# A change to a kernel

A Trainium2 kernel in raw Bass. Each change is traced through the code before it is run; then its result is given, and at the end why.

## The inputs

From the reference program:

~~~python
D_MODEL = 1024
BATCH = 1
SEQ = 256
DEPTH = 2
N_MEM = 256
N_MIXERS = 2
N_CONV_LAYERS = (DEPTH + 1) // 2
N_NSA_LAYERS = DEPTH // 2
CONV_WIDTH = 3
NSA_HEADS = 16
NSA_HEAD_DIM = D_MODEL // NSA_HEADS
NSA_KV_GROUPS = 4
NSA_HPG = NSA_HEADS // NSA_KV_GROUPS
CMP_BLOCK = 32
CMP_STRIDE = 16
CMP_HIDDEN = 2 * NSA_HEAD_DIM
SEL_BLOCK = 64
SEL_TOPK = 16
SEL_FORCE = 1.0e4
WINDOW = 512
Q_BLOCK = 128
XATTN_HEADS = 4
XATTN_HEAD_DIM = 128
XATTN_WIDTH = XATTN_HEADS * XATTN_HEAD_DIM
MIX_WIDTH = D_MODEL + XATTN_WIDTH
CONV_IN_WIDTH = 3 * D_MODEL + XATTN_WIDTH
NSA_IN_WIDTH = (NSA_HEADS * NSA_HEAD_DIM + 6 * NSA_KV_GROUPS * NSA_HEAD_DIM
                + 3 * NSA_HEADS + XATTN_WIDTH)
FFN_HIDDEN = ((8 * D_MODEL + 3 * 256 - 1) // (3 * 256)) * 256
REL_BUCKETS = 32
REL_MAX_DIST = 128
RMS_EPS = 1e-6
NEG = -1e30
kernel_name = "hybrid_shortconv_nsa_interleaved"
_drawn_inputs = setup_inputs
def setup_inputs(seed: int = 0) -> dict:
    key = jax.random.key(seed)
    ks = jax.random.split(key, 24)
    nrm = lambda k, shape, fan_in: jax.random.normal(k, shape, jnp.float32) * (fan_in ** -0.5)
    gain = lambda k, shape: 1.0 + 0.1 * jax.random.normal(k, shape, jnp.float32)
    return {
        "x": jax.random.normal(ks[0], (BATCH, SEQ, D_MODEL), jnp.float32),
        "mem": jax.random.normal(ks[1], (BATCH, N_MEM, D_MODEL), jnp.float32),
        "norm_mix_g": gain(ks[2], (DEPTH, D_MODEL)),
        "norm_mem_g": gain(ks[3], (DEPTH, D_MODEL)),
        "norm_ffn_g": gain(ks[4], (DEPTH, D_MODEL)),
        "norm_final_g": gain(ks[5], (D_MODEL,)),
        "w_in_conv": nrm(ks[6], (N_CONV_LAYERS, D_MODEL, CONV_IN_WIDTH), D_MODEL),
        "conv_w": nrm(ks[7], (N_CONV_LAYERS, CONV_WIDTH, D_MODEL), CONV_WIDTH),
        "w_in_nsa": nrm(ks[8], (N_NSA_LAYERS, D_MODEL, NSA_IN_WIDTH), D_MODEL),
        "cmp_pos_k": 0.1 * jax.random.normal(ks[9], (N_NSA_LAYERS, CMP_BLOCK, NSA_HEAD_DIM), jnp.float32),
        "cmp_w1_k": nrm(ks[10], (N_NSA_LAYERS, CMP_BLOCK * NSA_HEAD_DIM, CMP_HIDDEN), CMP_BLOCK * NSA_HEAD_DIM),
        "cmp_w2_k": nrm(ks[11], (N_NSA_LAYERS, CMP_HIDDEN, NSA_HEAD_DIM), CMP_HIDDEN),
        "cmp_pos_v": 0.1 * jax.random.normal(ks[12], (N_NSA_LAYERS, CMP_BLOCK, NSA_HEAD_DIM), jnp.float32),
        "cmp_w1_v": nrm(ks[13], (N_NSA_LAYERS, CMP_BLOCK * NSA_HEAD_DIM, CMP_HIDDEN), CMP_BLOCK * NSA_HEAD_DIM),
        "cmp_w2_v": nrm(ks[14], (N_NSA_LAYERS, CMP_HIDDEN, NSA_HEAD_DIM), CMP_HIDDEN),
        "rel_bias": 0.5 * jax.random.normal(ks[15], (REL_BUCKETS, NSA_HEADS), jnp.float32),
        "w_mem_kv": nrm(ks[16], (DEPTH, D_MODEL, 2 * XATTN_WIDTH), D_MODEL),
        "w_out": nrm(ks[17], (DEPTH, MIX_WIDTH, D_MODEL), MIX_WIDTH),
        "w_ffn_in": nrm(ks[18], (DEPTH, D_MODEL, 2 * FFN_HIDDEN), D_MODEL),
        "w_ffn_out": nrm(ks[19], (DEPTH, FFN_HIDDEN, D_MODEL), FFN_HIDDEN),
    }
def setup_inputs(seed=0):
    import zlib
    import numpy as np
    out = dict(_drawn_inputs(seed))
    spreads = {}
    factors = {'norm_mem_g': 5.544,
     'cmp_pos_k': 64.0,
     'cmp_pos_v': 3.762,
     'cmp_w1_k': 4.014,
     'cmp_w2_k': 3.787,
     'rel_bias': 2.959}
    for name, (base, spread) in spreads.items():
        noise = np.random.default_rng([zlib.crc32(name.encode()), seed]).standard_normal(out[name].shape)
        drawn = base * np.exp(spread * noise) if base else spread * noise
        out[name] = __import__('jax').numpy.asarray(drawn.astype(out[name].dtype))
    for name, factor in factors.items():
        out[name] = (out[name] * factor).astype(out[name].dtype)
    return out
~~~

## The kernel

This version passes the check below. Parts that the changes do not touch are left out, as marked.

~~~python
from contextlib import ExitStack
import numpy as np
import concourse.bass as bass
from concourse import mybir
ALU = mybir.AluOpType
ACT = mybir.ActivationFunctionType
AX_X = mybir.AxisListType.X
F32 = mybir.dt.float32
F32R = mybir.dt.float32r
P = 128
D, S, M = 1024, 256, 256
KT = D // P
TT = S // P
XH = 4
H, G, HPG, DK = 16, 4, 4, 64
MIXT = (D + XH * P) // P
FT = 2816 // P
CB, CS = 32, 16
NC = (S - CB) // CS + 1
BUCKETS = 32
CHUNK = 8 * P
RING = 6
RAW = RING // 2
AHEAD = 5
EPS = 1e-6
NEG = -1e30
FFN_LOOPS = (FT - 4) // 2
CONSTS = 7
SMALL = 16 * 6
XSCALE = float(P) ** -0.5
# ... lines 31 to 38 stand in the diff
    TOTAL += _count
COUNT = dict(PARTS)
LAST_DOWN = [START["mem_k1"] + 2, START["ffn1"] + 3 * FT - 1]
KEY_CHUNKS = [[START["mem_k0"] + a for a in range(XH)], [START["mem_k1"] + a for a in (0, 1, 3, 4)]]
MEM_UNITS = [("mem", a, t) for a in range(XH) for t in range(TT)]
NSA_UNITS = [[("nsa", g, t, a) for t in range(TT) for a in range(HPG)] for g in range(G)]
UNITS = MEM_UNITS + NSA_UNITS[0] + NSA_UNITS[1] + MEM_UNITS + NSA_UNITS[2] + NSA_UNITS[3]
FIRST_UNIT = [0, len(MEM_UNITS), len(UNITS)]
DRAIN = 5
OUT_ORDER = [list(range(MIXT)), [0, 1, 2, 3, 8, 9, 10, 11, 4, 5, 6, 7]]
def halves(items, starts):
    return [(r + half, item + (half,)) for item, r in zip(items, starts) for half in range(2)]
def by_step(pairs):
    return {r: [item for at, item in pairs if at == r] for r, _ in pairs}
BESIDE = [
    by_step([(r, ("out", j, half)) for j, r in enumerate([*range(KT), 9, 11, 12]) for half in range(2)]),
    by_step([(1, ("cmp_scores", 0)), (3, ("cmp_turn", 0)), (13, ("cmp_scores", 1)), (15, ("cmp_turn", 1))]
            + halves([("tile", "kq1", j) for j in range(6)], range(0, 12, 2))
            + halves([("tile", "xq1", j) for j in range(XH)], range(12, 20, 2))
            + halves([("out", j) for j in range(10)], [*range(20, 36, 2), 37, 39])),
]
def steps_of(layer):
    first, end = FIRST_UNIT[layer], FIRST_UNIT[layer + 1]
    return [(n, BESIDE[layer].get(n - first, [])) for n in range(first, end + DRAIN)]
def is_unit(layer, n):
    return FIRST_UNIT[layer] <= n < FIRST_UNIT[layer + 1]
def makes_output(n):
    return UNITS[n][2] == TT - 1 if UNITS[n][0] == "mem" else UNITS[n][3] == HPG - 1
def outputs_before(n, kind=None):
    return sum(makes_output(m) and kind in (None, UNITS[m][0]) for m in range(n))
def values_through(n):
    return sum(UNITS[m][0] == "nsa" or makes_output(m) for m in range(n + 1))
def keys_of(n):
    return TT if UNITS[n][0] == "mem" else 2 * (UNITS[n][2] + 1)
def build(nc, stream, xT, memT, gains, conv_w, cmp_pos, cmp_w2, rel_bias, dist_fwd, ident, outT):
    table_dram = nc.dram_tensor("bias_by_distance", (H, 2 * S), F32, kind="Internal").ap()
    with ExitStack() as ctx:
        def sb(name, shape, dt=F32):
            return ctx.enter_context(nc.sbuf_tensor(name, shape, dt))
        def sem(name):
            return ctx.enter_context(nc.semaphore(name))
        raw = sb("raw", [P, RAW, CHUNK])
        w_hi = sb("w_hi", [P, RING, CHUNK], F32R)
        w_lo = sb("w_lo", [P, RING, CHUNK], F32R)
        h = sb("h", [P, KT, S])
        mem = sb("mem", [P, KT, M])
        n_hi = sb("n_hi", [P, KT, S], F32R)
        n_lo = sb("n_lo", [P, KT, S], F32R)
        mix_hi = sb("mix_hi", [P, MIXT, S], F32R)
        mix_lo = sb("mix_lo", [P, MIXT, S], F32R)
        m_hi, m_lo = mix_hi[:, 0:KT], mix_lo[:, 0:KT]
        sq_sum = sb("sq_sum", [P, 2, S])
        rms = sb("rms", [P, S])
        rstd = sb("rstd", [P, S])
        mem_rstd = sb("mem_rstd", [P, M])
        rstd_sq = sb("rstd_sq", [P, S])
        rcol = sb("rcol", [P, 3, TT])
        gain = sb("gain", [P, 7, KT])
        taps = sb("taps", [P, 3, KT])
        ones = sb("ones", [P, P])
        idt = sb("idt", [P, P])
# ... lines 100 to 103 left out
        bias_c = sb("bias_c", [P, TT, H, NC])
# ... lines 105 to 115 left out
        v_nat = sb("v_nat", [P, TT, 2, G, DK])
        gate = sb("gate", [P, TT, 3, H])
        c_sb = v_nat[:, 0].rearrange("p b g d -> p b (g d)")
        conv = v_nat[:, 1].rearrange("p b g d -> p b (g d)")
# ... lines 120 to 123 left out
        vc = sb("vc", [P, G, HPG * DK])
        lc = sb("lc", [P, H, NC])
        pc = sb("pc", [P, H, 32])
        pcT = sb("pcT", [P, G * TT, P])
        att = sb("att", [P, 3, 2, S])
        probT = sb("probT", [P, 2, 4, P])
        xprobT = sb("xprobT", [P, 2, TT, P])
# ... lines 131 to 138 left out
        bank = [ctx.enter_context(nc.psum_tensor(f"bank{i}", [P, 512], F32)) for i in range(8)]
# ... lines 140 to 168 left out
        rcol_copied = sem("rcol_copied")
        mk_copied = sem("mk_copied")
        tile_copied = sem("tile_copied")
        rows_copied = sem("rows_copied")
# ... lines 173 to 188 left out
        kvc_ready = sem("kvc_ready")
        kvc_copied = sem("kvc_copied")
# ... lines 191 to 199 left out
        exp_ready = sem("exp_ready")
# ... lines 201 to 215 left out
        def tile_target(part, j):
            if part.startswith("xq"):
                return xq[:, j], XSCALE
            if part == "q0":
# ... lines 220 to 279 left out
        def _(act):
# ... lines 281 to 286 left out
            def split_to(end):
                while split[0] < min(end, TOTAL):
                    c = split[0]
                    split_hi(c, c % RING, 16 * (c // RAW + 1), c >= RING)
                    split[0] += 1
# ... lines 292 to 296 left out
            def copy_rows(part, outs, banks, factor):
                split_to(START[part] + 4 + AHEAD)
                act.wait_ge(chunk_done, START[part] + 4)
                for t, out in enumerate(outs):
                    nc.scalar.mul(out, bank[banks[t]][:], rcol[:, factor, t:t + 1]).then_inc(rows_copied, 1)
            def columns(k, factor):
                act.wait_ge(rcol_ready, k)
                nc.scalar.copy(rcol[:, factor], bank[7][:, 0:TT]).then_inc(rcol_copied, 1)
            def gained(name):
                src, hi = (mem, m_hi) if name.startswith("mem") else (h, n_hi)
# ... lines 307 to 349 left out
            def copy_turned(n):
                u = UNITS[n]
                act.wait_ge(turned, n + 1)
                if u[0] == "mem":
# ... lines 354 to 356 left out
                    out, blocks = xprobT[:, :, u[2]], TT
# ... lines 358 to 370 left out
            def attention(layer):
                chunk = START["out0"] if layer == 0 else START["kq1"]
                for n, beside in steps_of(layer):
                    split_to(chunk + AHEAD)
# ... lines 375 to 385 left out
            def ffn(layer):
                base = START[f"ffn{layer}"]
                def gate_silu(f, parity):
                    act.wait_ge(gate_scaled, f + (layer * FT + 1))
                    nc.scalar.activation(silu[:, parity], silu[:, parity], ACT.Silu).then_inc(silu_ready, 1)
                def hidden_hi(f, parity):
                    act.wait_ge(hid_ready, f + (layer * FT + 1))
# ... lines 393 to 395 left out
                split_to(base + 1 + AHEAD)
                root(f"f{layer}")
                split_to(base + 2 + AHEAD)
                gate_silu(0, 0)
                hidden_hi(0, 0)
                split_to(base + 4 + AHEAD)
                gate_silu(1, 1)
                hidden_hi(1, 1)
                if layer == 0:
                    gained("mem1")
                split_to(base + 5 + AHEAD)
                with act.Fori(0, FFN_LOOPS) as i:
                    k = [0]
                    for j in (0, 1):
                        split_loop(i, k, 1)
                        gate_silu(i * 2 + (2 + j), j)
                        split_loop(i, k, 1)
                        hidden_hi(i * 2 + (2 + j), j)
                        split_loop(i, k, 1)
                split[0] += FFN_LOOPS * RING
                for f in (FT - 2, FT - 1):
                    split_to(base + 3 * f + 1 + AHEAD)
                    gate_silu(f, f % 2)
                    hidden_hi(f, f % 2)
                if layer == 0:
                    split_to(LAST_DOWN[0] + 1 + AHEAD)
            act.wait_ge(consts_set, 2)
            nc.scalar.activation(warm[:], eps[:], ACT.Sqrt)
            split_to(1)
            gained("mem0")
            split_to(2)
            square("mem0")
            split_to(3)
            gained("x0")
            split_to(4)
            root("mem0")
            split_to(6)
            square("x0")
            split_to(START["mem_v0"] + 3)
            columns(1, 0)
            split_to(START["conv"] + 3)
            root("x0")
            act.wait_ge(rcol_copied, 1)
            copy_rows("mem_v0", [mv[:, t] for t in range(TT)], (2, 3), 0)
            split_to(START["conv"] + AHEAD)
            with act.Fori(0, KT // 2) as i:
                k = [0]
                for j in (0, 1):
                    split_loop(i, k, 2)
                    act.wait_ge(chunk_done, i * RING + (START["conv"] + 3 * j + 2))
                    nc.scalar.copy(c_sb[:, j], bank[j][:, 0:S]).then_inc(c_copied, 1)
                    split_loop(i, k, 1)
                    act.wait_ge(tok_ready, i * 2 + (j + 1))
                    nc.scalar.copy(mix_hi[:, bass.ds(i * 2 + j, 1)], conv[:, j:j + 1]).then_inc(tok_hi, 1)
            split[0] += 3 * KT
            act.wait_ge(table_stored, 16)
            attention(0)
            split_to(START["ffn0"] + AHEAD)
            ffn(0)
            gained("x1")
            square("x1")
            split_to(START["cmp_k"] + AHEAD)
            root("x1")
            copy_rows("mem_v1", [mv[:, t] for t in range(TT)], (0, 1), 0)
            for kv, w1 in enumerate(("w1_k", "w1_v")):
                split_to(START[("cmp_k", "cmp_v")[kv]] + 2 + AHEAD)
# ... lines 462 to 481 stand in the diff
            nc.scalar.activation(warm[:], eps[:], ACT.Sqrt)
            square("end")
            for m in range(KT):
                nc.scalar.mul(mem[:, m], h[:, m], gain[:, NORMS.index("end"), m:m + 1]).then_inc(out_gained, 1)
                if m == 3:
                    root("end")
        @block.vector
        def _(dve):
            split = [0]
            steps = [0]
            def link(ins):
                steps[0] += 1
                ins.then_inc(dve_step, 1)
                dve.wait_ge(dve_step, steps[0])
            def split_lo(c, slot):
                dve.wait_ge(hi_ready, c + 1)
                nc.vector.tensor_tensor(w_lo[:, slot], raw[:, slot % RAW], f32(w_hi[:, slot]), ALU.subtract)\
                    .then_inc(lo_ready, 1)
            def split_to(end):
                while split[0] < min(end, TOTAL):
                    split_lo(split[0], split[0] % RING)
                    split[0] += 1
            def split_loop(i, k, count):
                for _ in range(count):
                    c = split[0] + k[0]
                    split_lo(i * RING + c, c % RING)
                    k[0] += 1
            his = [0]
            residuals = [0]
            def add_residual(done, b):
                if b < 3:
                    dve.wait_ge(bank_done, residuals[0] // 4 * 3 + b + 1)
                else:
                    dve.wait_ge(chunk_done, done)
                hh = h[:, 2 * b:2 * b + 2]
                nc.vector.tensor_tensor(hh, bank[b][:].rearrange("p (m s) -> p m s", m=2), hh, ALU.add)\
                    .then_inc(residual_added, 1)
                residuals[0] += 1
            def gained_lo(name, m):
                src, hi, lo = (mem, m_hi, m_lo) if name.startswith("mem") else (h, n_hi, n_lo)
                dve.wait_ge(gain_loaded, 16)
                if name == "x0":
                    dve.wait_ge(x_loaded, 16)
                elif not name.startswith("mem"):
                    dve.wait_ge(residual_added, KT // 2 * (SUMMED.index(name) - 2) + m // 2 + 1)
                dve.wait_ge(n_hi_ready, his[0] + 1)
                nc.vector.scalar_tensor_tensor(out=lo[:, m], in0=src[:, m],
                                               scalar=gain[:, NORMS.index(name), m:m + 1], in1=f32(hi[:, m]),
                                               op0=ALU.mult, op1=ALU.subtract).then_inc(n_lo_ready, 1)
                his[0] += 1
            def add_squares(name):
                k = SUMMED.index(name)
                dve.wait_ge(sq_ready, KT // 2 * k + 2)
                if k:
                    dve.wait_ge(sum_ready, k)
                nc.vector.tensor_tensor(sq_sum[:], sq[name][0][:], sq[name][1][:], ALU.add).then_inc(sq_added, 1)
                for m in (2, 3):
                    dve.wait_ge(sq_ready, KT // 2 * k + m + 1)
                    dve.wait_ge(sq_added, ADDS * k + m - 1)
                    nc.vector.tensor_tensor(sq_sum[:], sq_sum[:], sq[name][m][:], ALU.add).then_inc(sq_added, 1)
                dve.wait_ge(sq_added, ADDS * k + 3)
# ... lines 543 to 558 left out
            def copy_tile(c, out, scale, banks=(0, 1)):
                dve.wait_ge(chunk_done, c + 1)
                tile = bank[banks[tiles[0] % len(banks)]][:, 0:S]
                nc.vector.scalar_tensor_tensor(out=out, in0=tile, scalar=scale, in1=rstd[:],
                                               op0=ALU.mult, op1=ALU.mult).then_inc(tile_copied, 1)
                tiles[0] += 1
            def copy_tiles(part, first, end, banks=(0, 1)):
                for n in range(first, end):
                    split_to(START[part] + n + AHEAD)
                    copy_tile(START[part] + n, *tile_target(part, n), banks)
# ... lines 569 to 573 left out
            def largest(n):
# ... lines 575 to 581 left out
                keys, head = (u[2] + 1) * P, u[1] * HPG + u[3]
# ... lines 583 to 586 left out
            def scale(n):
# ... lines 588 to 594 left out
                keys, head = (u[2] + 1) * P, u[1] * HPG + u[3]
# ... lines 596 to 607 left out
            def compressed(pair):
# ... lines 609 to 612 left out
                heads = slice(2 * HPG * pair, 2 * HPG * (pair + 1))
                lcs = lc[:].rearrange("p (t o a) c -> p t o (a c)", t=TT, o=2)
                biases = bias_c[:, :, heads].rearrange("p t (o a) c -> p t o (a c)", o=2)
                for odd in range(2):
                    ins = nc.vector.tensor_tensor(lcs[:, :, odd], cmp_bank(odd)[:, 0:TT * HPG * NC].rearrange(
                        "p (t x) -> p t x", t=TT), biases[:, :, odd], ALU.add)
# ... lines 619 to 627 left out
                scaled = colc[:, 3].rearrange("p (t h) -> p t h", t=TT)
# ... lines 629 to 631 left out
            def attention(layer):
                chunk = START["out0"] if layer == 0 else START["kq1"]
                for n, beside in steps_of(layer):
# ... lines 635 to 638 left out
                    split_to(chunk + AHEAD)
# ... lines 640 to 652 left out
            def ffn(layer):
                base = START[f"ffn{layer}"]
                def scale_gate_up(f, parity, done):
                    dve.wait_ge(chunk_done, done)
                    if not (layer == 0 and isinstance(f, int) and f < 2):
                        dve.wait_ge(hid_lo_ready, f + (layer * FT - 1))
# ... lines 659 to 662 left out
                def hidden(f, parity):
                    count = f + (layer * FT + 1)
# ... lines 665 to 668 left out
                def hidden_lo(f, parity):
                    dve.wait_ge(hid_hi_ready, f + (layer * FT + 1))
# ... lines 671 to 673 left out
                residual_and_gain(START[f"out{layer}"] + MIXT, name)
                split_to(base + 1 + AHEAD)
                inverse(name)
                for f in (0, 1):
                    scale_gate_up(f, f, base + 2 + 2 * f)
                    split_to(base + 2 + 2 * f + AHEAD)
# ... lines 680 to 684 left out
                split_to(base + 5 + AHEAD)
# ... lines 686 to 696 left out
                for f in (FT - 2, FT - 1):
                    scale_gate_up(f, f % 2, base + 3 * f + 1)
                    split_to(base + 3 * f + 1 + AHEAD)
                    hidden(f, f % 2)
                    hidden_lo(f, f % 2)
                if layer == 0:
                    split_to(LAST_DOWN[0] + 1 + AHEAD)
# ... lines 704 to 724 left out
            split_to(START["conv"] + AHEAD)
# ... lines 726 to 729 left out
                done = [0]
                def chain(ins):
                    done[0] += 1
                    ins.then_inc(dve_step, 1)
                    dve.wait_ge(dve_step, i * per + (conv_steps + done[0]))
                for j in (0, 1):
                    ft = i * 2 + j
                    split_loop(i, k, 2)
                    dve.wait_ge(c_copied, ft + 1)
                    chain(nc.vector.tensor_tensor(vpad[:, j, 2:S + 2], bank[j][:, S:2 * S], c_sb[:, j], ALU.mult))
                    chain(nc.vector.tensor_tensor(vpad[:, j, 2:S + 2], vpad[:, j, 2:S + 2], rstd_sq[:], ALU.mult))
                    chain(nc.vector.tensor_scalar(conv[:, j], vpad[:, j, 0:S], taps[:, 0, bass.ds(ft, 1)], None, ALU.mult))
                    for tap in (1, 2):
                        chain(nc.vector.scalar_tensor_tensor(out=conv[:, j], in0=vpad[:, j, tap:tap + S],
                                                             scalar=taps[:, tap, bass.ds(ft, 1)], in1=conv[:, j],
                                                             op0=ALU.mult, op1=ALU.add))
                    chain(nc.vector.tensor_tensor(conv[:, j], conv[:, j], rstd[:], ALU.mult))
                    dve.wait_ge(chunk_done, i * RING + (START["conv"] + 3 * j + 3))
                    nc.vector.tensor_tensor(conv[:, j], bank[4 + j][:, 0:S], conv[:, j], ALU.mult).then_inc(tok_ready, 1)
                    split_loop(i, k, 1)
                    dve.wait_ge(tok_hi, ft + 1)
                    nc.vector.tensor_tensor(mix_lo[:, bass.ds(ft, 1)], conv[:, j:j + 1], f32(mix_hi[:, bass.ds(ft, 1)]),
                                            ALU.subtract).then_inc(tok_lo, 1)
                    dve.wait_ge(tok_lo, ft + 1)
                assert done[0] == per
            steps[0] += per * (KT // 2)
            split[0] += 3 * KT
            copy_tiles("xq0", 0, XH, (2, 3, 6, 7))
            attention(0)
            split_to(START["ffn0"] + AHEAD)
            ffn(0)
            split_to(KEY_CHUNKS[1][2] + 1 + AHEAD)
            memory_keys(1, 0)
            memory_keys(1, 1)
            split_to(START["cmp_k"] + AHEAD)
            inverse("x1")
            split_to(START["cmp_k"] + AHEAD)
            def blocks(kv, part):
                for pair in range(2):
                    dve.wait_ge(chunk_done, START[part] + pair + 1)
                    link(nc.vector.tensor_tensor(silu[:, pair], bank[2 + pair][:, 0:S], rstd[:], ALU.mult))
                    for gg in range(2):
                        for half in range(2):
                            src = silu[64 * gg:64 * gg + 64, pair, CS * half:CS * (half + NC)]
                            at = slice(64 * half, 64 * half + 64)
                            ins = nc.vector.tensor_tensor(
                                r_raw[at, :, (2 * pair + gg) * NC:(2 * pair + gg + 1) * NC],
                                src.rearrange("p (c l) -> p l c", l=CS),
                                pos[at, kv, :, None].to_broadcast([64, CS, NC]), ALU.add)
                ins.then_inc(blocks_ready, 1)
            def blocks_low(kv):
                dve.wait_ge(blocks_hi, kv + 1)
                nc.vector.tensor_tensor(r_split[:, :, 1], r_raw, f32(r_split[:, :, 0]), ALU.subtract).then_inc(blocks_lo, 1)
            def hidden_sum(kv, part):
                parts = bank[4][:, 0:2 * G * NC].rearrange("p (b x) -> p b x", b=2)
                dve.wait_ge(chunk_done, START[part] + 2)
                nc.vector.tensor_copy(hmid[:, kv], parts[:, 0]).then_inc(hmid_copied, 1)
                dve.wait_ge(hmid_copied, kv + 1)
                nc.vector.tensor_tensor(hmid[:, kv], hmid[:, kv], parts[:, 1], ALU.add).then_inc(hmid_summed, 1)
            split_to(START["cmp_k"] + 2 + AHEAD)
            blocks(0, "cmp_k")
# ... lines 791 to 796 stand in the diff
            dve.wait_ge(blocks_lo, 1)
            blocks(1, "cmp_v")
# ... lines 799 to 808 stand in the diff
            dve.wait_ge(kvc_ready, 2)
            for a in range(HPG):
                nc.vector.tensor_copy(vc[32 * a:32 * a + NC, :, a * DK:(a + 1) * DK],
                                      bank[5][0:NC, 0:G * DK].rearrange("p (g d) -> p g d", g=G))\
                    .then_inc(kvc_copied, 1)
            split_to(START["gates"] + 1 + AHEAD)
# ... lines 815 to 821 stand in the diff
                last = (t + 1) * P - CB
                blocks_seen = min(NC, last // CS + 1)
                stop = last - blocks_seen * CS
                ins = nc.vector.tensor_copy(bias_c[:, t, :, 0:blocks_seen],
                                            bias[:, :, last:(None if stop < 0 else stop):-CS])
            link(ins)
            attention(1)
            split_to(START["ffn1"] + AHEAD)
            ffn(1)
            inverse("end")
            for n in range(DVE_PAIRS):
                dve.wait_ge(out_gained, 2 * n + 2)
                out = mem[:, 2 * n:2 * n + 2]
                nc.vector.tensor_tensor(out, out, rstd[:, None].to_broadcast([P, 2, S]), ALU.mult).then_inc(out_ready, 1)
        @block.tensor
        def _(pe):
            def half_of(half):
                return range(KT) if half is None else range(half * KT // 2, (half + 1) * KT // 2)
            def three_passes(out, slot, cols, x_hi, x_lo, start, stop, **kw):
                nc.tensor.matmul(out, w_hi[:, slot, cols], x_hi, start=start, stop=False, **kw)
                nc.tensor.matmul(out, w_hi[:, slot, cols], x_lo, start=False, stop=False, **kw)
                return nc.tensor.matmul(out, w_lo[:, slot, cols], x_hi, start=False, stop=stop, **kw)
            def project(c, slot, out, x_hi, x_lo, normed=None, half=None):
                pe.wait_ge(lo_ready, c + 1)
                for kt in half_of(half):
                    if normed is not None:
                        pe.wait_ge(n_lo_ready, normed * KT + kt + 1)
                    ins = three_passes(out, slot, slice(kt * P, kt * P + P), x_hi[:, kt], x_lo[:, kt],
                                       kt == 0, kt == KT - 1)
                if half != 0:
                    ins.then_inc(chunk_done, 1)
            copied = [0]
            def project_tile(c, x_hi, x_lo, banks=(0, 1), half=None):
                if copied[0] >= len(banks):
                    pe.wait_ge(tile_copied, copied[0] - len(banks) + 1)
                project(c, c % RING, bank[banks[copied[0] % len(banks)]][:, 0:S], x_hi, x_lo, None, half)
                copied[0] += half != 0
            def project_tiles(part, x_hi, x_lo, banks=(0, 1)):
                for n in range(COUNT[part]):
                    project_tile(START[part] + n, x_hi, x_lo, banks)
            def project_rows(part, x_hi, x_lo, banks):
                for j in range(4):
                    c = START[part] + j
                    slot = c % RING
                    pe.wait_ge(lo_ready, c + 1)
                    for kt in (2 * j, 2 * j + 1):
                        cols = slice(kt % 2 * 512, kt % 2 * 512 + 512)
                        for t in range(TT):
                            at = slice(t * P, t * P + P)
                            out = bank[banks[t]][:]
                            nc.tensor.matmul(out, x_hi[:, kt, at], w_hi[:, slot, cols], start=kt == 0, stop=False)
                            nc.tensor.matmul(out, x_lo[:, kt, at], w_hi[:, slot, cols], start=False, stop=False)
                            ins = nc.tensor.matmul(out, x_hi[:, kt, at], w_lo[:, slot, cols],
                                                   start=False, stop=kt == KT - 1)
                    ins.then_inc(chunk_done, 1)
            squares = [0]
            def sum_squares():
                k = squares[0]
                pe.wait_ge(sq_added, ADDS * (k + 1))
                if k:
                    pe.wait_ge(rms_ready, k)
# ... lines 883 to 897 left out
            def scores(n):
# ... lines 899 to 901 left out
                if n < FIRST_UNIT[1]:
                    pe.wait_ge(tile_copied, u[1] + 1)
# ... lines 904 to 923 left out
            def values(n):
# ... lines 925 to 937 left out
                if a == 0:
                    pe.wait_ge(pcT_copied, g // 2 + 1)
                    for half in range(2):
                        nc.tensor.matmul(bank[7][:, half * P:half * P + P], vc[:, g, half * P:half * P + P],
                                         pcT[:, g * TT + t], start=half == 0, stop=False, skip_group_check=True)
                for br in range(2):
                    for kt in range(t + 1):
                        last = a == HPG - 1 and br == 1 and kt == t
                        ins = nc.tensor.matmul(bank[7][DK * (a % 2):DK * (a % 2) + DK, a // 2 * P:a // 2 * P + P],
                                               v_nat[:, kt, br, g], probT[:, n % 2, br * (t + 1) + kt],
                                               start=False, stop=last, skip_group_check=True)
                ins.then_inc(values_done, 1)
            def compressed_scores(pair):
                pe.wait_ge(kvc_copied, 1 + HPG)
                pe.wait_ge(rows_copied, 3 * TT)
                if pair:
                    pe.wait_ge(pcT_copied, pair)
                for odd in range(2):
                    for t in range(TT):
                        for a in range(HPG):
                            at, g = t * HPG + a, 2 * pair + odd
# ... lines 959 to 961 left out
            def compressed_turn(pair):
                pe.wait_ge(pc_ready, pair + 1)
                for k in range(2 * TT):
                    odd, t = divmod(k, TT)
                    at = (t * 2 + odd) * HPG
                    ins = nc.tensor.transpose(bank[2][:, k * P:k * P + P],
                                              pc[:, at:at + HPG].rearrange("p h c -> p (h c)"), idt[:])
                ins.then_inc(pcT_ready, 1)
            def mix_out(layer, j, half=None):
                c, kt = START[f"out{layer}"] + j, OUT_ORDER[layer][j]
                if j == 0:
                    pe.wait_ge(tile_copied, copied[0] if layer else 2)
                    pe.wait_ge(rows_copied, (3 if layer else 1) * TT)
# ... lines 975 to 980 left out
                accumulate(c, c % RING, mix_hi[:, kt], mix_lo[:, kt], j == 0, j == MIXT - 1, half)
            def attention(layer):
                chunk, outs = (START["out0"] if layer == 0 else START["kq1"]), 0
                for n, beside in steps_of(layer):
# ... lines 985 to 990 left out
                    for what, *which in beside:
                        if what == "tile":
                            project_tile(chunk, n_hi, n_lo, half=which[-1])
# ... lines 994 to 1003 left out
                for j in range(outs, MIXT):
                    mix_out(layer, j)
            def ffn(layer):
                base = START[f"ffn{layer}"]
                def gate_up(f, parity, c, slot, normed=None):
                    if not (layer == 0 and isinstance(f, int) and f < 2):
                        pe.wait_ge(up_scaled, f + (layer * FT - 1))
                    for j in range(2):
                        project(c + j, (slot + j) % RING, bank[4 + parity][:, j * S:j * S + S], n_hi, n_lo,
                                normed if j == 0 else None)
                def down(f, parity, c, slot, first=False, last=False):
                    pe.wait_ge(hid_lo_ready, f + (layer * FT + 1))
# ... lines 1016 to 1025 left out
                for f in (FT - 2, FT - 1):
# ... lines 1027 to 1029 left out
                if layer == 0:
                    pe.wait_ge(up_scaled, FT - 1)
                    memory_key(1, 0)
                    memory_key(1, 1)
                down(FT - 1, (FT - 1) % 2, LAST_DOWN[layer], LAST_DOWN[layer], last=True)
                if layer == 0:
                    pe.wait_ge(up_scaled, FT)
# ... lines 1037 to 1039 left out
            def columns(k, norm, source):
                pe.wait_ge(rstd_ready, SUMMED.index(norm) + 1)
                pe.wait_ge(rms_ready, SUMMED.index(norm) + 1)
                for t in range(TT):
                    ins = nc.tensor.matmul(bank[7][:, t:t + 1], source[:, t * P:t * P + P], idt[:, 0:1],
                                           start=True, stop=True)
                ins.then_inc(rcol_ready, 1)
            memory_key(0, 0, NORMS.index("mem0"))
            memory_key(0, 1)
            pe.wait_ge(consts_set, CONSTS)
            sum_squares()
            memory_key(0, 2)
            memory_key(0, 3)
            pe.wait_ge(small_loaded, SMALL)
            nc.tensor.matmul(bank[6][0:H, :], tab[:], fwd, start=True, stop=True).then_inc(table_ready, 1)
            columns(1, "mem0", mem_rstd)
            project_rows("mem_v0", m_hi, m_lo, (2, 3))
            pe.wait_ge(rcol_copied, 1)
            sum_squares()
            def conv_tile(j, c, slot, normed=None):
                project(c, slot % RING, bank[j][:, 0:S], n_hi, n_lo, normed)
                project(c + 1, (slot + 1) % RING, bank[j][:, S:2 * S], n_hi, n_lo)
                project(c + 2, (slot + 2) % RING, bank[4 + j][:, 0:S], n_hi, n_lo)
            pe.wait_ge(mk_copied, 2)
            base = START["conv"]
            for j in (0, 1):
                conv_tile(j, base + 3 * j, base + 3 * j, None if j else NORMS.index("x0"))
            with pe.Fori(1, KT // 2) as i:
                for j in (0, 1):
                    pe.wait_ge(tok_ready, i * 2 + (j - 1))
                    conv_tile(j, i * RING + (base + 3 * j), base + 3 * j)
            pe.wait_ge(rows_copied, TT)
            pe.wait_ge(table_copied, 1)
            pe.wait_ge(rms_ready, 2)
            project_tiles("xq0", n_hi, n_lo, (2, 3, 6, 7))
            pe.wait_ge(tok_ready, KT)
            attention(0)
            ffn(0)
            memory_key(1, 2)
            memory_key(1, 3)
            pe.wait_ge(residual_added, KT - 2)
            project_rows("mem_v1", m_hi, m_lo, (0, 1))
            pe.wait_ge(residual_added, KT)
            sum_squares()
            def raw_blocks(part, normed=None):
                for pair in range(2):
                    c = START[part] + pair
                    project(c, c % RING, bank[2 + pair][:, 0:S], n_hi, n_lo, None if pair else normed)
            def hidden(kv, part):
                pe.wait_ge(blocks_lo, kv + 1)
                for j in range(2):
                    c = START[part] + j
                    pe.wait_ge(lo_ready, c + 1)
                    for l in range(8):
                        ll = 8 * j + l
                        cols = slice(l * P, l * P + P)
                        nc.tensor.matmul(bank[4][:, 0:2 * G * NC], w_hi[:, c % RING, cols],
                                         r_split[:, ll].rearrange("p b x -> p (b x)"), start=ll == 0, stop=False,
                                         skip_group_check=True)
                        ins = nc.tensor.matmul(bank[4][:, 0:G * NC], w_lo[:, c % RING, cols], r_split[:, ll, 0],
                                               start=False, stop=ll == CS - 1, skip_group_check=True)
                    ins.then_inc(chunk_done, 1)
            raw_blocks("cmp_k", NORMS.index("x1"))
# ... lines 1103 to 1119 stand in the diff
                    cols = slice(kt * 3 * H, (kt + 1) * 3 * H)
                    nc.tensor.matmul(out, n_hi[:, kt, at], w_hi[:, c % RING, cols], start=kt == 0, stop=False)
                    nc.tensor.matmul(out, n_lo[:, kt, at], w_hi[:, c % RING, cols], start=False, stop=False)
                    ins = nc.tensor.matmul(out, n_hi[:, kt, at], w_lo[:, c % RING, cols], start=False, stop=kt == KT - 1)
            ins.then_inc(chunk_done, 1)
            pe.wait_ge(hmid_ready, 2)
            pe.wait_ge(kvc_copied, 1)
            for g in range(G):
                ins = nc.tensor.matmul(bank[5][0:NC, g * DK:(g + 1) * DK], hmid[:, 1, g * NC:(g + 1) * NC],
# ... lines 1129 to 1135 stand in the diff
            ffn(1)
            sum_squares()
def layout(x):
    def tiles(w):
        k, n = w.shape
        return w.reshape(k // P, P, n // P, P).transpose(2, 1, 0, 3).reshape(n // P, P, k)
    def rows(w):
        return w.reshape(4, 2, P, 512).transpose(0, 2, 1, 3).reshape(4, P, CHUNK)
    def by_input(w):
        return w.reshape(-1, P, CHUNK)
    conv, nsa = x["w_in_conv"][0], x["w_in_nsa"][0]
    kv0 = H * DK
    kvs = [nsa[:, kv0 + i * G * DK:kv0 + (i + 1) * G * DK] for i in range(6)]
    gates = nsa[:, kv0 + 6 * G * DK:kv0 + 6 * G * DK + 3 * H]
    q = nsa[:, :H * DK].reshape(D, G // 2, 2, HPG, DK).transpose(0, 1, 3, 2, 4).reshape(D, H * DK)
    gate_chunk = np.zeros((1, P, CHUNK), np.float32)
    gate_chunk[0, :, :KT * 3 * H] = gates.reshape(KT, P, 3 * H).transpose(1, 0, 2).reshape(P, KT * 3 * H)
    def w1(w):
        w = w.reshape(2, CS, DK, P).transpose(0, 2, 1, 3).reshape(P, 2, CHUNK)
        return w.transpose(1, 0, 2)
    def ffn(i):
        w = tiles(x["w_ffn_in"][i])
        gate, up, out = w[:FT], w[FT:], by_input(x["w_ffn_out"][i])
        parts = [gate[0], up[0]]
        for f in range(1, FT):
            parts += [gate[f], up[f], out[f - 1]]
        return np.stack(parts + [out[FT - 1]])
    b, c, u = (tiles(conv[:, i * D:(i + 1) * D]) for i in range(3))
    parts = {
        "conv": np.stack([c, u, b], 1).reshape(3 * KT, P, CHUNK),
        "xq0": tiles(conv[:, 3 * D:]), "xq1": tiles(nsa[:, -XH * P:]),
        "cmp_k": tiles(kvs[0]), "cmp_v": tiles(kvs[1]),
        "w1_k": w1(x["cmp_w1_k"][0]), "w1_v": w1(x["cmp_w1_v"][0]),
        "nat_v": rows(np.concatenate([kvs[3], kvs[5]], 1)), "gates": gate_chunk,
    }
    for i in range(2):
        parts[f"kq{i}"] = np.concatenate([tiles(kvs[2])[i:i + 1], tiles(kvs[4])[i:i + 1], tiles(q)[4 * i:4 * i + 4]])
        parts[f"mem_k{i}"] = tiles(x["w_mem_kv"][i][:, :XH * P])
        parts[f"mem_v{i}"] = rows(x["w_mem_kv"][i][:, XH * P:])
        parts[f"out{i}"] = by_input(x["w_out"][i])[OUT_ORDER[i]]
        parts[f"ffn{i}"] = ffn(i)
    parts["kq0"], parts["q0"] = parts["kq0"][:3], parts["kq0"][3:]
    parts["mem_k1"] = np.concatenate([parts["mem_k1"][:2], parts["ffn0"][-1:], parts["mem_k1"][2:]])
    parts["ffn0"] = parts["ffn0"][:-1]
    for name, count in PARTS:
        assert parts[name].shape == (count, P, CHUNK), name
    def features(a):
        return a.reshape(-1, KT, P).transpose(2, 1, 0)
    gains = np.stack([x["norm_mem_g"][0], x["norm_mix_g"][0], x["norm_ffn_g"][0],
                      x["norm_mem_g"][1], x["norm_mix_g"][1], x["norm_ffn_g"][1], x["norm_final_g"]])
    def positions(p):
        return p.reshape(2, CS, DK).transpose(0, 2, 1).reshape(P, CS)
    dist = np.arange(-DIST0, DIST0)
    near = BUCKETS // 2
    far = near + (np.log(np.maximum(dist, 1).astype(np.float32) / np.float32(near))
                  / np.float32(np.log(128 / near)) * (BUCKETS - near)).astype(np.int32)
    bucket = np.where(dist < 0, BUCKETS, np.where(dist < near, dist, np.minimum(far, BUCKETS - 1)))
    forward = (np.arange(BUCKETS + 1)[:, None] == bucket).astype(np.float32)
    return {
        "stream": np.concatenate([parts[name] for name, _ in PARTS]),
        "xT": features(x["x"][0]), "memT": features(x["mem"][0]),
# ... lines 1197 to 1215 left out
~~~

## The check

Each version is built for the chip and then run in the instruction-level simulator with its race detector on. The run must end, and the outputs must be finite and agree with the reference within bounds. A version can fail by a data race, a semaphore race, a deadlock, NaN or inf, wrong values, a read of memory that it has not written, or a refusal by the build. The simulator fills memory that was never written with NaN and refuses most reads of bytes that still belong to an earlier tile.

## Change 1, to the kernel above

~~~diff
--- before.py
+++ after.py
@@ -31,8 +31,8 @@
 SCALE = float(DK) ** -0.5
 DIST0 = S
 PARTS = [("mem_k0", 4), ("mem_v0", 4), ("conv", 3 * KT), ("xq0", 4), ("out0", MIXT), ("ffn0", 3 * FT - 1),
-         ("mem_k1", 5), ("mem_v1", 4), ("cmp_k", 2), ("kq0", 3), ("w1_k", 2), ("cmp_v", 2), ("q0", 3), ("w1_v", 2),
-         ("gates", 1), ("nat_v", 4), ("kq1", 6), ("xq1", 4), ("out1", MIXT), ("ffn1", 3 * FT)]
+         ("mem_k1", 5), ("mem_v1", 4), ("cmp_k", 2), ("kq0", 3), ("q0", 3), ("w1_k", 2), ("cmp_v", 2), ("nat_v", 4),
+         ("w1_v", 2), ("gates", 1), ("kq1", 6), ("xq1", 4), ("out1", MIXT), ("ffn1", 3 * FT)]
 START, TOTAL = {}, 0
 for _name, _count in PARTS:
     START[_name] = TOTAL
@@ -462,20 +462,21 @@
                 act.wait_ge(blocks_ready, kv + 1)
                 nc.scalar.copy(r_split[:, :, 0], r_raw).then_inc(blocks_hi, 1)
                 if kv == 0:
-                    split_to(START["w1_k"] + AHEAD)
+                    split_to(START["q0"] + AHEAD)
                     columns(2, 1)
                     nc.scalar.mul(rcol[:, 2], bank[7][:, 0:TT], -1.0).then_inc(rcol_copied, 1)
+                else:
+                    act.wait_ge(rcol_copied, 3)
+                    copy_rows("nat_v", [v_nat[:, t].rearrange("p b g d -> p (b g d)") for t in range(TT)], (0, 1), 1)
                 split_to(START[w1] + 2 + AHEAD)
                 act.wait_ge(hmid_summed, kv + 1)
                 nc.scalar.activation(hmid[:, kv], hmid[:, kv], ACT.Silu).then_inc(hmid_ready, 1)
             split_to(START["gates"] + 1 + AHEAD)
             act.wait_ge(chunk_done, START["gates"] + 1)
-            act.wait_ge(rcol_copied, 3)
             for t in range(TT):
                 ins = nc.scalar.activation(gate[:, t].rearrange("p b h -> p (b h)"),
                                            bank[6][:, t * 3 * H:(t + 1) * 3 * H], ACT.Exp, scale=rcol[:, 2, t:t + 1])
             ins.then_inc(gate_exp, 1)
-            copy_rows("nat_v", [v_nat[:, t].rearrange("p b g d -> p (b g d)") for t in range(TT)], (2, 3), 1)
             attention(1)
             split_to(START["ffn1"] + AHEAD)
             ffn(1)
@@ -791,6 +792,7 @@
             copy_tiles("kq0", 0, 1, (0, 1, 6))
             blocks_low(0)
             copy_tiles("kq0", 1, 3, (0, 1, 6))
+            copy_tiles("q0", 0, 3, (0, 1, 6))
             split_to(START["cmp_v"] + AHEAD)
             hidden_sum(0, "w1_k")
             split_to(START["cmp_v"] + 2 + AHEAD)
@@ -799,10 +801,8 @@
             dve.wait_ge(kvc_ready, 1)
             nc.vector.tensor_copy(kc[:], bank[5][:, 0:G * NC].rearrange("p (g c) -> p g c", g=G))\
                 .then_inc(kvc_copied, 1)
-            copy_tiles("q0", 0, 1, (0, 1, 6))
             dve.wait_ge(chunk_done, START["w1_k"] + 2)
             blocks_low(1)
-            copy_tiles("q0", 1, 3, (0, 1, 6))
             split_to(START["gates"] + AHEAD)
             hidden_sum(1, "w1_v")
             dve.wait_ge(consts_set, CONSTS)
@@ -815,7 +815,7 @@
             dve.wait_ge(gate_exp, 1)
             link(nc.vector.tensor_scalar(gate[:], gate[:], 1.0, None, ALU.add))
             link(nc.vector.reciprocal(gate[:], gate[:]))
-            split_to(START["nat_v"] + COUNT["nat_v"] + AHEAD)
+            split_to(START["kq1"] + AHEAD)
             dve.wait_ge(bias_loaded, 16)
             dve.wait_ge(consts_set, CONSTS)
             for t in range(TT):
@@ -1103,17 +1103,18 @@
             pe.wait_ge(rows_copied, 2 * TT)
             project_tiles("kq0", n_hi, n_lo, (0, 1, 6))
             columns(2, "x1", rstd)
+            project_tiles("q0", n_hi, n_lo, (0, 1, 6))
             pe.wait_ge(mk_copied, 4)
             hidden(0, "w1_k")
             pe.wait_ge(blocks_ready, 1)
             raw_blocks("cmp_v")
             pe.wait_ge(hmid_ready, 1)
             nc.tensor.matmul(bank[5][:, 0:G * NC], w2[:, 0], hmid[:, 0], start=True, stop=True).then_inc(kvc_ready, 1)
-            project_tiles("q0", n_hi, n_lo, (0, 1, 6))
+            pe.wait_ge(tile_copied, copied[0])
+            project_rows("nat_v", n_hi, n_lo, (0, 1))
             hidden(1, "w1_v")
             c = START["gates"]
             pe.wait_ge(lo_ready, c + 1)
-            pe.wait_ge(tile_copied, copied[0])
             for t in range(TT):
                 at, out = slice(t * P, t * P + P), bank[6][:, t * 3 * H:(t + 1) * 3 * H]
                 for kt in range(KT):
@@ -1129,7 +1130,8 @@
                                        w2[:, 1, 0:DK], start=True, stop=True)
             ins.then_inc(kvc_ready, 1)
             pe.wait_ge(blocks_ready, 2)
-            project_rows("nat_v", n_hi, n_lo, (2, 3))
+            pe.wait_ge(rows_copied, 3 * TT)
+            pe.wait_ge(kvc_copied, 1 + HPG)
             pe.wait_ge(rcol_copied, 3)
             pe.wait_ge(gate_exp, 1)
             attention(1)
~~~

### Trace

1. Hunks in order.
   - `PARTS`: the section from `kq0` to `gates` becomes kq0 3, q0 3, w1_k 2, cmp_v 2, nat_v 4, w1_v 2, gates 1.
   - ACT: the split target in the first trip becomes `q0`+5. `copy_rows("nat_v", ...)` moves into trip kv=1, with banks (0, 1), and `rcol_copied` 3 moves with it.
   - DVE: all three q0 copies move before `hidden_sum(0)`. The last split target becomes `kq1`+5.
   - PE: q0 moves after `columns(2)`. nat_v moves before `hidden(1)` in banks 0, 1, behind the `tile_copied` wait. Waits on `rows_copied` 3*TT and `kvc_copied` 1+HPG are added before `attention(1)`.

2. Do chunk numbers still agree with PE issue order? Let q0 start at Q. Then kq0 = Q-3..Q-1, q0 = Q..Q+2, w1_k = Q+3, Q+4, cmp_v = Q+5, Q+6, nat_v = Q+7..Q+10, w1_v = Q+11, Q+12, gates = Q+13, and kq1 starts at Q+14. PE issues `raw_blocks("cmp_k")`, kq0, q0, `hidden(0)`, cmp_v, nat_v, `hidden(1)`, gates, each raising `chunk_done` once per chunk in that order. The old section also sums to 17, so kq1 and later starts keep their slots. `layout` concatenates by `PARTS`, and each name keeps its shape. The numbering agrees.

3. Does the ring stall in the first half? `split_hi` is partly hidden, but `c >= RING` marks slot reuse, so chunk c is taken to need chunk c-6 consumed, and raw slot reuse to need the low part of c-3.
   - ACT `split_to(START["q0"] + AHEAD)` reaches Q+4 and needs Q-2 consumed, which is a kq0 tile. PE runs kq0 without q0.
   - `columns(2, 1)` on ACT waits for `rcol_ready` 2, which PE raises right after kq0.
   - DVE copies kq0 tile 0, runs `blocks_low(0)` (ACT gave `blocks_hi` 1 before its split), then copies kq0 1, 2. It then runs q0 with targets Q+5, Q+6, Q+7. The last chunk, Q+6, needs Q consumed, and Q's own low part was made earlier.
   - ACT `split_to(START["w1_k"] + 2 + AHEAD)` reaches Q+9 and needs Q+3 consumed. `hidden(0)` consumes it after `blocks_lo` 1, already given. There is no cycle.

4. Does PE reuse banks safely for q0? `project_tile` waits `tile_copied` for `copied[0] - len(banks) + 1`, so q0 tile 0 waits for the matching kq0 copy. DVE makes all kq0 copies before the q0 copies, so order and count match. `columns` uses bank 7, not 0, 1, 6. That closes.

5. Second half, ring and deadlock. DVE splits to Q+10, runs `hidden_sum(0)` on `chunk_done` Q+5, then splits to Q+12, so chunk Q+11 has its low part. `blocks(1, "cmp_v")` needs Q+7 done; PE ran cmp_v after `blocks_ready` 1. ACT gives `hmid_ready` 1, splits to Q+12, sees `blocks_ready` 2, and gives `blocks_hi` 2.
   - PE's bank 5 product follows `hmid_ready` 1, and DVE copies `kc` on `kvc_ready` 1. `blocks_low(1)` then proceeds, since `blocks_hi` 2 precedes `copy_rows` on ACT.
   - PE's `tile_copied` wait is met by step 3. All four nat_v chunks already have low parts, so nat_v runs without the later splits.
   - ACT `copy_rows` splits to Q+16; chunk Q+15 needs Q+9 consumed, the third nat_v chunk. DVE `split_to(START["gates"] + AHEAD)` to Q+18 follows ACT and needs Q+11 consumed for chunk Q+17, the first w1_v chunk.
   - `hidden(1)` needs `blocks_lo` 2 and the low parts of Q+11, Q+12. The latter comes from DVE with the high part made inside `copy_rows`. ACT's target Q+18 follows its row copies, whose wait is `chunk_done` Q+11, met when nat_v ends. No cycle here.

6. Tail. `hidden_sum(1)` waits Q+13 done, ACT silus, and PE gates need Q+13 split, covered by Q+18. `kvc_copied` 1 is already up. DVE waits `kvc_ready` 2, and PE gives it after `hmid_ready` 2. ACT's gates target Q+19 needs chunk Q+12 consumed. DVE's final `kq1`+5 is Q+19 as well, so its high parts exist. DVE's `gate_exp` wait comes after ACT's exponential, which no longer precedes any row copy.

7. Are banks 0 and 1 free for nat_v, and safe afterwards? `pe.wait_ge(tile_copied, copied[0])` covers every DVE tile read; mem_v1 reads were covered by `rows_copied` 2*TT before kq0. Each bank gets `start=kt == 0` over its full 512 columns, so stale accumulate bits are cleared, as the Trainium skill's PSUM page says of the first matmul. ACT reads at `chunk_done` Q+11, after nat_v's last matmul. While it reads, PE is in banks 4 and 6. Then `rows_copied` 3*TT = 6 (two each from mem_v0, mem_v1, nat_v) guards `attention(1)`.

8. Other banks. Bank 4: `hidden(1)` follows `hmid_ready` 1, which follows DVE's reads. Bank 6: gates come after the same `tile_copied` wait, still earlier on PE. Banks 2, 3: `blocks_ready` 2 stays before attention. Bank 5: the new `kvc_copied` 5 covers the `vc` copies. Bank 7: `rcol_copied` 3 remains. Bank collisions are thereby excluded.

9. Operands of the early rows: does `rcol[:, 1]` exist? `columns(2, 1)` raises `rcol_copied` to 2 and the -1 scaling to 3; the moved wait stands before `copy_rows`, and before the gate exponential that reads `rcol[:, 2]`. Correct.

10. SBUF targets. `v_nat` aliases `c_sb` and `conv`, last used in layer 0's conv loop, ended long before. `r_split` high is rewritten after `hmid_summed` 1, its low half after `chunk_done` w1_k+2; both follow PE's reads. `r_raw` is rewritten after `blocks_lo` 1. The definitions of `r_raw`, `r_split` and the q0 target are left out: an alias between `r_raw` and q tiles or `v_nat` would break the new order, and no printed line shows one.

11. Does attention's count logic shift? `copied` and `tiles` rise in the same order, kq0 then q0 then later tiles, and `compressed_scores` waits keep their totals.

12. Weighing: nothing fails on the printed lines. The riskiest new access is nat_v into banks 0, 1, closed by the `tile_copied` wait before it and `rows_copied` 3*TT after it. The residual doubt is hidden aliasing. A pass is expected.

Verdict before the run: it passes the check (chance of passing: 82 in 100).

### Result

The version passed the check.

## Why change 1 passed

A near version failed with a data race:

~~~text
PsumBankConflict: PSUM bank conflict (core 0): DVE READ(bank5) and the earlier PE WRITE(bank5) both use PSUM bank 5, partitions 0-31, and nothing orders them: the earlier instruction is PE instruction #3293 and engine DVE is only synchronized with PE instructions through #3278.
Prior Instruction I-4838 :  PE Matmult wait:S[exp_ready]>=8 out=[dt.float32@bank5_set:[[512, 128], [1, 128]]] in=[dt.float32@ks_set:[[1024, 64], [1, 128]], dt.float32@mem_set+256:[[2048, 64], [1, 128]]] start_tensor_calc=True stop_tensor_calc=True tile_size=(64, 128) tile_position=(0, 0) 
[cut]
~~~

From that version to this one:

~~~diff
--- before.py
+++ after.py
@@ -1132,4 +1132,5 @@
             pe.wait_ge(blocks_ready, 2)
             pe.wait_ge(rows_copied, 3 * TT)
+            pe.wait_ge(kvc_copied, 1 + HPG)
             pe.wait_ge(rcol_copied, 3)
             pe.wait_ge(gate_exp, 1)
~~~

The closest risk is bank 5. The second-part products write `bank[5][0:NC, ...]`, and DVE then takes four copies of it into `vc`, each raising `kvc_copied`; with the `kc` copy that makes 1+4 = 5. PE goes on to `attention(1)`, whose score matmuls write bank 5. The added `pe.wait_ge(kvc_copied, 1 + HPG)` orders those copies before any of them.

The near version lacks only that line. Its message has a PE write of bank 5, read from `ks_set`, then an unordered DVE read on partitions 0-31, with DVE synchronized with PE only through #3278. The read is likely a `vc` copy, because NC = 15 rows lie in partitions 0-31. `gate_exp` says nothing of these copies, and `compressed_scores` waits for them only from a later step.

Before the change the protection was likely indirect. DVE made `kq1` chunk 0 (`gates`+5) only after the `vc` copies, in `split_to(START["gates"] + 1 + AHEAD)`. Now `nat_v` precedes `gates`, so `kq1` starts at `gates`+1 and its first four chunks are split before the copies. The order inside PE's attention loop is left out.

The rule comes from the message, and the Trainium skill's PSUM page agrees: two engines must not use one bank and quadrant unordered.

The trace in hindsight. Step 8 decided it: "Bank 5: the new `kvc_copied` 5 covers the `vc` copies" names the line whose absence fails in the near version, and 1+HPG is 5. The ring counts of steps 2, 3, 5 and 6 recompute as written. Step 12 ranked `nat_v` in banks 0 and 1 as riskiest, while the near run shows bank 5 was the tight place. Step 8 did not ask what had ordered bank 5 before the chunks moved. Step 3 guessed the left-out slot-reuse waits, and step 10 left the aliasing of `r_raw`, `r_split` and the q0 target open; the pass settles both doubts for the simulator only. Chip behaviour is not run.

To carry over. When weight chunks are reordered in a shared stream, check which PSUM reads had been covered only because a later chunk's `lo_ready` came after them, and that an explicit wait now orders each such read before the bank's next write.
